# A change to a kernel

A Trainium2 kernel in Tile. Each change is traced through the code before it is run; then its result is given, and at the end why.

## The inputs

From the reference program:

~~~python
D_MODEL = 1024
BATCH = 1
SEQ = 256
DEPTH = 2
CHUNK = 64
Q_BLOCK = 128
LN_EPS = 1e-5
DEEPNORM_ALPHA = (2 * DEPTH) ** 0.25
DEEPNORM_BETA = (8 * DEPTH) ** -0.25
D_FF = 2816
FFN_RES = 0.5
H_A = 8
HD_A = 64
ROT_A = HD_A // 4
ROPE_THETA = 500000.0
A_W = H_A * 2 * HD_A
H_B = 16
P_B = 64
D_INNER = H_B * P_B
G_B = 2
N_B = 128
CONV_B = 4
CONV_DIM = D_INNER + 2 * G_B * N_B
H_C = 16
HD_C = 64
C_W = H_C * HD_C
N_BRANCH = 3
BR_W = 1024
_SEGMENTS = (A_W, A_W, A_W, D_INNER, CONV_DIM, H_B, C_W, C_W, C_W, N_BRANCH * D_MODEL)
SPLIT_POINTS = tuple(int(v) for v in np.cumsum(_SEGMENTS)[:-1])
N_IN = int(sum(_SEGMENTS))
DEPTH_2 = 1
D_MIX = D_MODEL
HEAD_DIM = 64
GDN_HEADS = (D_MIX // 2) // HEAD_DIM
GDN_WIDTH = GDN_HEADS * HEAD_DIM
CONV_K = 4
SWA_Q_HEADS = (D_MIX // 2) // HEAD_DIM
SWA_KV_HEADS = 2
SWA_GROUP = SWA_Q_HEADS // SWA_KV_HEADS
SWA_Q_WIDTH = SWA_Q_HEADS * HEAD_DIM
SWA_KV_WIDTH = SWA_KV_HEADS * HEAD_DIM
WINDOW = 128
BLOCK = 128
N_GROUPS = 4
def setup_inputs(seed=0):
    out = dict(first_inputs(seed))
    for name, value in second_inputs(seed + 1).items():
        if name != "x":
            out[name + "_2"] = value
    return out
def setup_inputs(seed=0):
    import zlib
    import numpy as np
    out = dict(_drawn_inputs(seed))
    spreads = {}
    factors = {'gate_bias': 8.0,
     'diff_lambda': 3.077,
     'diff_subln_g': 8.0,
     'ssm_conv_b': 7.289,
     'ssm_D': 8.0,
     'ssm_norm_g': 8.0,
     'b_ada_2': 4.749,
     'gdn_out_norm_2': 3.968,
     'q_norm_2': 8.0,
     'k_norm_2': 8.0,
     'sinks_2': 64.0,
     'b_group_2': 24.557,
     'b_router_2': 27.769}
    for name, (base, spread) in spreads.items():
        noise = np.random.default_rng([zlib.crc32(name.encode()), seed]).standard_normal(out[name].shape)
        drawn = base * np.exp(spread * noise) if base else spread * noise
        out[name] = jnp.asarray(drawn.astype(out[name].dtype))
    for name, factor in factors.items():
        out[name] = (out[name] * factor).astype(out[name].dtype)
    return out
~~~

## The kernel

This version passes the check below. Parts that the changes do not touch are left out, as marked.

~~~python
import math
from contextlib import ExitStack
import concourse.bass as bass
import concourse.tile as tile
from concourse import mybir
F32 = mybir.dt.float32
F32R = mybir.dt.float32r
BF16 = mybir.dt.bfloat16
I32 = mybir.dt.int32
AF = mybir.ActivationFunctionType
ALU = mybir.AluOpType
AX = mybir.AxisListType
PSUM = bass.MemoryType.PSUM
D = 1024
S = 256
NB = 2
KD = 8
# ... lines 18 to 36 left out
K_ID, K_U, K_SUF, K_NU, K_NONE, K_STR, K_CAU, K_CHK = (128 * i for i in range(8))
def constants():
    import numpy as np
    i = np.arange(128)
    a, b = i[:, None], i[None, :]
    chk = np.zeros((128, 128))
# ... lines 43 to 49 stand in the diff
    ], axis=1).astype(np.float32)
    inv = np.float32(500000.0) ** (-np.arange(8, dtype=np.float32) * np.float32(2.0) / np.float32(16))
    ang = np.arange(S, dtype=np.float32)[:, None] * inv[None, :]
    rope = np.concatenate([np.cos(ang), np.sin(ang)], axis=1).astype(np.float32)
    inv2 = np.float32(10000.0) ** (-np.arange(32, dtype=np.float32) / np.float32(32))
    row = np.concatenate([np.tile(np.concatenate([inv2, i]), (128, 1)), a], axis=1).astype(np.float32)
    return {"ctab": t, "rope": rope, "levels": np.concatenate(levels, axis=1).astype(np.float32),
            "crow": row}
class Net:
    def __init__(self, ctx, tc, I):
        self.tc, self.nc, self.I = tc, tc.nc, I
        nc = self.nc
        E = ctx.enter_context
        self.const = E(tc.tile_pool(name="const", bufs=1))
        self.raw_p = E(tc.tile_pool(name="raw_p", bufs=4))
        self.hi_p = E(tc.tile_pool(name="hi_p", bufs=5))
        self.lo_p = E(tc.tile_pool(name="lo_p", bufs=5))
        self.big = E(tc.tile_pool(name="big", bufs=14))
        self.route_p = E(tc.tile_pool(name="route_p", bufs=1))
        self.ln_p = E(tc.tile_pool(name="ln_p", bufs=1))
        self.small = E(tc.tile_pool(name="small", bufs=2))
        self.s2 = E(tc.tile_pool(name="s2", bufs=8))
        self.s1 = E(tc.tile_pool(name="s1", bufs=4))
        self.s0 = E(tc.tile_pool(name="s0", bufs=3))
        self.pj = E(tc.tile_pool(name="pj", bufs=3, space=PSUM))
        self.acc = E(tc.tile_pool(name="acc", bufs=5, space=PSUM))
        self.dram = E(tc.tile_pool(name="dram", bufs=1, space=bass.MemoryType.DRAM))
        self.items, self.active = [], []
    def setup(self):
        nc, I = self.nc, self.I
        T = self.const.tile([128, 3 * 128], F32, name="ctab")
        nc.sync.dma_start(T[:, 0:128], I["ctab"][:, 0:128])
        self.ident, self.U, self.SUF = (T[:, o:o + 128] for o in (K_ID, K_U, K_SUF))
# ... lines 83 to 87 left out
    def setup1(self):
        nc, I, T = self.nc, self.I, self.ctab
        nc.sync.dma_start(T[:, 128:384], I["ctab"][:, 128:384])
        T2 = self.t8([128, 1, 640], F32, "ctab2")[:, 0, :]
# ... lines 92 to 94 left out
        B = self.const.tile([128, 704], BF16, name="bmask")
# ... lines 96 to 108 left out
    def t8(self, shape, dt, name):
        t = self.big.tile([128, 2048], dt, name=name, tag="b8")
        n = shape[1] * shape[2]
        return t[:, :n].rearrange("p (a b) -> p a b", a=shape[1])
    def bank(self, shape, name="y", pj=False):
        t = self.pj.tile([128, 512], F32, name="ps", tag="ps") if pj else self.acc.tile([128, 512], F32, name=name, tag="y")
        n = 1
        for v in shape[1:]:
            n *= v
        t = t[:, :n]
        if len(shape) == 3:
            return t.rearrange("p (a b) -> p a b", a=shape[1])
        return t
    def sc(self, shape, dt, name, prv=False):
        n = 1
        for v in shape[1:]:
            n *= v
        if prv:
            t = self.s0.tile([128, 512], dt, name=name, tag="sp")
        elif n <= 256:
            t = self.s1.tile([128, 256], dt, name=name, tag="sh")
        else:
            t = self.s2.tile([128, 512], dt, name=name, tag="sc")
        t = t[:, :n]
        if len(shape) == 2:
            return t
        if len(shape) == 3:
            return t.rearrange("p (a b) -> p a b", a=shape[1])
        return t.rearrange("p (a b c) -> p a b c", a=shape[1], b=shape[2])
    def W(self, src, a, b, fn):
        self.items.append(("w", src, a, b, fn))
    def DO(self, fn):
        self.items.append(("do", fn))
    def GO(self, fn, name, n=1):
        self.items.append(("go", fn, name, n))
    def JOIN(self, *names):
        self.items.append(("join", names))
    def step(self, only=None):
        for c in list(self.active):
            if only is not None and c[2] not in only:
                continue
            for _ in range(c[1]):
                if next(c[0], self) is self:
                    self.active.remove(c)
                    break
    def execute(self, ahead=2):
        ws = [it for it in self.items if it[0] == "w"]
        loaded, nxt = [], 0
        for it in self.items:
            if it[0] == "do":
                it[1]()
            elif it[0] == "go":
                self.active.append((it[1](), it[3], it[2]))
            elif it[0] == "join":
                while any(c[2] in it[1] for c in self.active):
                    self.step(it[1])
            else:
                while nxt < len(ws) and len(loaded) <= ahead:
                    loaded.append(self.wload(*ws[nxt][1:4]))
                    nxt += 1
                it[4](*loaded.pop(0))
                self.step()
        while self.active:
            self.step()
    def wload(self, src, a, b):
        n = a * b
        raw = self.raw_p.tile([128, 1024], F32, name="raw", tag="raw")
        rv = raw[:, :n].rearrange("p (a b) -> p a b", a=a)
        srcs = src if isinstance(src, list) else [(slice(0, b), src)]
# ... lines 178 to 181 left out
        self.split(hi[:, :n], lo[:, :n], raw[:, :n])
        return (hi[:, :n].rearrange("p (a b) -> p a b", a=a), lo[:, :n].rearrange("p (a b) -> p a b", a=a))
    def mm3(self, out, ah, al, bh, bl, start, stop):
        mm = self.nc.tensor.matmul
        mm(out, ah, bh, start=start, stop=False)
        mm(out, ah, bl, start=False, stop=False)
        mm(out, al, bh, start=False, stop=stop)
    def split(self, hi, lo, src):
        self.nc.scalar.copy(hi, src)
        self.nc.vector.tensor_tensor(lo, src, hi.bitcast(F32), op=ALU.subtract)
    def split_s(self, hi, lo, src, scale):
        self.nc.scalar.activation(hi, src, AF.Copy if isinstance(scale, float) else AF.Identity, scale=scale)
        self.nc.vector.scalar_tensor_tensor(lo, src, scale, hi.bitcast(F32), op0=ALU.mult, op1=ALU.subtract)
# ... lines 195 to 198 left out
    def transposes(self, src, n=4):
        pt = self.bank([128, n, 128])
        for k in range(n):
            self.nc.tensor.transpose(pt[:, k, :], src[:, k * 128:(k + 1) * 128], self.ident)
        return pt
    def mm_tok(self, ys, tb, ah, al, wh, wl, start, stop):
        mm = self.nc.tensor.matmul
        t = slice(tb * 128, tb * 128 + 128)
        for j, y in enumerate(ys):
            c = slice(j * 512, min(j * 512 + 512, wh.shape[1]))
            mm(y, ah[:, t], wh[:, c], start=start, stop=False)
            mm(y, ah[:, t], wl[:, c], start=False, stop=False)
        for j, y in enumerate(ys):
            c = slice(j * 512, min(j * 512 + 512, wh.shape[1]))
            mm(y, al[:, t], wh[:, c], start=False, stop=stop)
    def tok(self, xT, w, c0, fn, n=512, lead=False):
        kn = 1024 // n
        parts = KD // kn
        st = {}
        def one(j, wh, wl, tb):
            xh, xl = xT()
            for q in range(kn):
                k = kn * j + q
                self.mm_tok([st["ys"][tb]], tb, xh[:, k, :], xl[:, k, :], wh[:, q, :], wl[:, q, :], k == 0, k == KD - 1)
        def tile(j):
            def run(wh, wl):
                if j == 0:
                    st["ys"] = [self.pj.tile([128, 512], F32, name="ps", tag="ps")[:, 0:n] for _ in range(NB)]
                    st["w"] = []
                st["w"].append((wh, wl))
                if lead:
                    if j == parts - 1:
                        for tb in range(NB):
                            for i, wt in enumerate(st["w"]):
                                one(i, *wt, tb)
                else:
                    for tb in range(NB):
                        one(j, wh, wl, tb)
                if j == parts - 1:
                    fn(*st["ys"])
            return run
        for j in range(parts):
            self.W(w[:, kn * j:kn * j + kn, c0:c0 + n], kn, n, tile(j))
    def fm(self, xT, w, c0, fn):
        st = {}
        def tile(j):
            def run(wh, wl):
                xh, xl = xT()
                if j == 0:
                    st["a"] = (wh, wl)
                    return
                ps = self.pj.tile([128, 512], F32, name="ps", tag="ps").rearrange("p (a b) -> p a b", a=2)
                for q in range(2):
                    c = slice(q * 128, q * 128 + 128)
                    for k in range(KD):
                        h, l = st["a"] if k < 4 else (wh, wl)
                        self.mm3(ps[:, q, :], h[:, k % 4, c], l[:, k % 4, c], xh[:, k, :], xl[:, k, :], k == 0, k == KD - 1)
                fn(ps)
            return run
        for j in range(2):
            self.W(w[:, 4 * j:4 * j + 4, c0:c0 + 256], 4, 256, tile(j))
    def narrow(self, xT, w, c0, fn):
        nc = self.nc
        def post(y):
            yield
            pd = self.bank([128, 2, 16])
            for tb in range(NB):
                nc.tensor.transpose(pd[:, tb, :], y[0:16, tb * 128:tb * 128 + 128], self.ident[0:16, 0:16])
            yield from fn(pd)
        def run(wh, wl):
            xh, xl = xT()
            ps = self.pj.tile([128, 512], F32, name="ps", tag="ps")[0:16, 0:S]
            for k in range(KD):
                self.mm3(ps, wh[:, k, :], wl[:, k, :], xh[:, k, :], xl[:, k, :], k == 0, k == KD - 1)
            y = self.sc([128, S], F32, "nar")
# ... lines 274 to 283 stand in the diff
                if k == 0:
                    st["ys"] = [[self.bank([128, 512]) for _ in range(2)] for _ in range(NB)]
                    st["w"] = []
                if k == max(kt - 10, 0) and pre is not None:
                    pre()
                if k < kt - last:
                    for tb in range(NB):
                        one(k, (wh, wl), tb)
                    return
                st["w"].append((wh, wl))
                if k == kt - 1:
                    for tb in range(NB):
                        for i, wt in enumerate(st["w"]):
                            one(kt - last + i, wt, tb)
# ... lines 298 to 304 stand in the diff
        def pre():
            t = self.t8([128, 2, D], F32, "lngb")
            for i, src in enumerate((g, b)):
                nc.sync.dma_start(t[:, i, :], src.rearrange("(o n) -> o n", o=1).broadcast_to([128, D]))
            st["gb"] = t
            st["x"] = self.t8([128, NB, D], F32, "x")
            if mod:
                st["m"] = self.modrows(0, 1, "gain1")
                st["h"] = self.t8([128, NB, D], F32, "h1")
        def fn(tb, ys):
            x = S_["x"][:, tb, :]
            sb = self.small.tile([128, 2, 6], F32, name="st", tag="st")
            for n in range(2):
                c = slice(n * 512, n * 512 + 512)
# ... lines 319 to 324 left out
            for n in range(2):
                c = slice(n * 512, n * 512 + 512)
                nc.vector.scalar_tensor_tensor(x[:, c], x[:, c], mv[:, 0:1], st["gb"][:, 0, c], op0=ALU.subtract, op1=ALU.mult)
# ... lines 328 to 334 left out
        return pre, fn
    def to_T(self, S_, x):
        xh = self.t8([128, KD, S], F32R, "xh")
        xl = self.t8([128, KD, S], F32R, "xl")
        for tb in range(NB):
            for j in range(2):
                pt = self.transposes(x[:, tb, j * 512:(j + 1) * 512])
                o = (slice(None), slice(4 * j, 4 * j + 4), slice(tb * 128, tb * 128 + 128))
                self.split(xh[o], xl[o], pt)
        S_["xT"] = (xh, xl)
    def ffn(self, S_, w_in, w_out, g, b, mod=False):
# ... lines 346 to 350 left out
        def h_tile(kk):
            if kk % 8 == 0:
                H[kk // 8] = (self.t8([128, KD, S], F32R, "hh"), self.t8([128, KD, S], F32R, "hl"))
            h, l = H[kk // 8]
            return h[:, kk % 8, :], l[:, kk % 8, :]
        def lead():
            st = {"w": []}
            def tile(j):
                def run(wh, wl):
                    st["w"].append((wh, wl))
                    if j < 3:
                        return
                    hs = []
                    for tb in range(NB):
                        t = slice(tb * 128, tb * 128 + 128)
                        xh, xl = xT()
                        ps = self.pj.tile([128, 512], F32, name="ps", tag="ps")
                        for s in range(2):
                            for k in range(KD):
                                h, l = st["w"][2 * s + k // 4]
                                self.mm3(ps[:, s * 256:(s + 1) * 256], xh[:, k, t], xl[:, k, t], h[:, k % 4, :], l[:, k % 4, :],
                                         k == 0, k == KD - 1)
                        sg = self.sc([128, 256], F32, "sg", True)
                        nc.scalar.activation(sg, ps[:, 0:256], AF.Silu)
                        nc.vector.scalar_tensor_tensor(sg, sg, 0.5, ps[:, 256:512], op0=ALU.mult, op1=ALU.mult)
                        hs.append(sg)
                    o = [h_tile(0), h_tile(1)]
                    def post():
                        for tb in range(NB):
                            t = slice(tb * 128, tb * 128 + 128)
                            pt = self.transposes(hs[tb], 2)
                            self.split(H[0][0][:, 0:2, t], H[0][1][:, 0:2, t], pt)
                        yield
                    self.active.append((post(), 1, "post"))
                return run
            for j in range(4):
                c0 = (j // 2) * D_FF
                self.W(win[:, 4 * (j % 2):4 * (j % 2) + 4, c0:c0 + 256], 4, 256, tile(j))
        def pair(f):
            st = {}
            def gate(ps):
                st["sg"] = sg = self.sc([128, 2, S], F32, "sg", True)
                nc.scalar.activation(sg, ps, AF.Silu)
            def up(ps):
# ... lines 395 to 400 left out
                self.split(h[:, k:k + 2, :], l[:, k:k + 2, :], sg)
# ... lines 402 to 406 left out
        pre, fn = self.finisher(S_, g, b, mod)
        self.outp(lambda k: (H[k // 8][0][:, k % 8, :], H[k // 8][1][:, k % 8, :]), wout, KF, fn, pre=pre)
    def columns(self, l, L):
        nc, I = self.nc, self.I
# ... lines 411 to 422 left out
        V = self.ln_p.tile([128, 3, 16], F32, name="ssmv", tag="ssmv")
# ... lines 424 to 428 left out
        C = self.ln_p.tile([128, 128], F32, name="cols", tag="cols")
# ... lines 430 to 441 left out
        nc.vector.tensor_reduce(ld, lp, axis=AX.X, op=ALU.add)
# ... lines 443 to 449 left out
    def mixer(self, S_, l, L):
        nc, I = self.nc, self.I
# ... lines 452 to 458 left out
        def values(name, n):
            def fn(*ps):
# ... lines 461 to 484 left out
        def zgate(n):
            def fn(*ps):
# ... lines 487 to 498 left out
        def gate(r):
# ... lines 500 to 502 left out
            def fn(ps, j):
# ... lines 504 to 508 left out
        def branch(r, o, i):
            wb = I["w_branch"][l, r].rearrange("(k p) n -> p k n", p=128)
            def fn(ps, j):
# ... lines 512 to 533 left out
        wo = I["w_mix_out"][l].rearrange("(k p) n -> p k n", p=128)
        pre, fn = self.finisher(S_, I["ln2_g"][l], I["ln2_b"][l])
# ... lines 536 to 619 left out
    def pipe(self, n, stages, rest, ready=None):
        for t in range(n + len(stages) - 1):
            while ready is not None and not ready(t):
                yield
            for i in reversed(range(len(stages))):
                if 0 <= t - i < n:
                    stages[i](t - i)
            for _ in range(rest):
                yield
    def softplus(self, out, x, n):
# ... lines 630 to 632 left out
        ts, tt = nc.vector.tensor_scalar, nc.vector.tensor_tensor
# ... lines 634 to 637 left out
        tt(s, e, a, op=ALU.mult)
        tt(s2, s, s, op=ALU.mult)
# ... lines 640 to 643 left out
        tt(a, a, s, op=ALU.mult)
        nc.vector.scalar_tensor_tensor(out, x, 0.0, a, op0=ALU.max, op1=ALU.add)
    def steps(self, L, pd):
        nc = self.nc
        V = L["V"]
# ... lines 649 to 664 left out
    def conv(self, L, j, ps):
# ... lines 666 to 676 left out
        dst = L["X"][f // 8][:, f % 8:f % 8 + 2, :]
        nc.scalar.activation(dst, a, AF.Tanh, scale=0.5)
        nc.vector.scalar_tensor_tensor(dst, dst, 1.0, a, op0=ALU.add, op1=ALU.mult)
    def mamba(self, L):
        nc = self.nc
        X, V, dt, dA, eb, zs = (L[k] for k in ("X", "V", "dt", "dA", "eb", "zs"))
# ... lines 683 to 698 left out
        P = {}
# ... lines 700 to 711 left out
        def s2(h):
# ... lines 713 to 715 left out
            py, e = P["y"], P.pop(("e", h))
# ... lines 717 to 752 left out
    def stick(self, L):
        nc = self.nc
        nu, none = self.NU[:, 0:128], self.NU[:, 128:129].to_broadcast([128, 128])
        P = {}
        flat = lambda a: a.rearrange("p a b -> p (a b)")
        def s1(t):
            qT, kT = L["qc"], L["kc"]
            p = slice(64 * (t % 2), 64 * (t % 2) + 64)
            A, B = self.bank([128, 2, S]), self.bank([128, 2, 128])
# ... lines 762 to 785 left out
        def s2(t):
# ... lines 787 to 791 left out
            A = self.bank([128, 2, S])
# ... lines 793 to 818 left out
    def setup2(self):
        nc, I = self.nc, self.I
# ... lines 821 to 832 left out
        V = self.const.tile([128, 192], F32, name="vec2")
# ... lines 834 to 842 left out
        nc.tensor.transpose(ps, R, self.ident)
        C = self.const.tile([128, 128], F32, name="cols2")
        nc.vector.tensor_copy(C, ps)
        nc.scalar.activation(C[:, 112:120], C[:, 112:120], AF.Silu)
        nc.vector.tensor_scalar(C[:, 120:121], C[:, 120:121], 0.5, None, op0=ALU.mult)
        self.c2 = C
# ... lines 849 to 852 left out
    def rope2(self, tabs):
        nc, I = self.nc, self.I
        P = self.sc([128, 2], I32, "pos")
# ... lines 856 to 878 left out
        for g in ("q_norm_2", "k_norm_2"):
            T = tabs[:, len(self.rot), :, :, :]
            gv = self.v2[g].rearrange("p (a b) -> p a b", a=2)
            for tb in range(NB):
                for i, x in enumerate((c, s)):
                    nc.vector.tensor_tensor(T[:, tb, i, :].rearrange("p (a b) -> p a b", a=2), gv,
                                            x[:, tb:tb + 1, :].to_broadcast([128, 2, 32]), op=ALU.mult)
            self.rot[g] = T
    def modulation(self):
        nc, I = self.nc, self.I
        w = I["w_ada_2"][0].rearrange("(k p) n -> p k n", p=128)
        M = self.const.tile([128, 48], F32, name="mod")
        for s in range(6):
            acc = self.t8([128, 1, 1024], F32, "macc")[:, 0, :]
            for k in range(KD):
                raw = self.raw_p.tile([128, 1024], F32, name="raw", tag="raw")
                nc.sync.dma_start(raw, w[:, k, s * 1024:(s + 1) * 1024])
                yield
                c = self.c2[:, 112 + k:113 + k]
                if k == 0:
                    nc.vector.tensor_scalar(acc, raw, c, None, op0=ALU.mult)
                else:
                    nc.vector.scalar_tensor_tensor(acc, raw, c, acc, op0=ALU.mult, op1=ALU.add)
# ... lines 902 to 905 left out
            nc.vector.tensor_tensor(M[:, 8 * s:8 * s + 8], pm, self.c2[:, 8 * s:8 * s + 8], op=ALU.add)
        for i, s in ((0, 1), (1, 4)):
            nc.vector.scalar_tensor_tensor(M[:, 8 * s:8 * s + 8], M[:, 8 * s:8 * s + 8], 1.0,
                                           self.c2[:, 48 + 8 * i:56 + 8 * i], op0=ALU.add, op1=ALU.mult)
        yield
        pt = self.bank([128, 128])
        nc.tensor.transpose(pt[0:48, :], M, self.ident)
# ... lines 913 to 916 left out
    def modrows(self, s0, s1, name):
        t = self.t8([128, 2, D], F32, name)
        for i, s in enumerate((s0, s1)):
            row = self.mod[8 * s:8 * s + 8, :].rearrange("(o f) p -> o (f p)", o=1)
            self.nc.sync.dma_start(t[:, i, :], row.broadcast_to([128, D]))
        return t
    def modnorm(self, x, G, out):
# ... lines 924 to 929 left out
        self.rsqrt(ss[:, 0:1], ss[:, 0:1], 1.0 / D, EPS2)
        for n in range(2):
            c = slice(n * 512, n * 512 + 512)
# ... lines 933 to 935 left out
    def block2(self, S_, us):
        nc, I = self.nc, self.I
        w = I["w_in_2"][0].rearrange("(k p) n -> p k n", p=128)
        xT = lambda: S_["xT"]
        B = {"done": set()}
        self.B = B
        def alloc():
            B["X"] = (self.t8([128, 8, S], F32, "gqk"), self.t8([128, 4, S], F32, "gv"))
            t = self.big.tile([128, 2048], F32, name="sqkv", tag="b8")
            B["QV"] = t[:, 0:1536].rearrange("p (t n) -> p t n", t=2)
# ... lines 946 to 955 stand in the diff
                nc.scalar.copy(B["QV"][:, tb, 0:512].rearrange("p (j a d) -> p a j d", a=2, j=4),
                               ps[tb].rearrange("p (a j d) -> p a j d", a=2, j=4))
        def kv_out(*ps):
            for tb in range(NB):
                nc.scalar.copy(B["QV"][:, tb, 512:768], ps[tb])
# ... lines 961 to 968 left out
        self.narrow(xT, w, 2048, lambda pd: self.gates(B, pd))
        for j in (2, 3, 0, 1, 4, 5):
            self.fm(xT, w, j * 256, lambda ps, j=j: self.conv2(B, j, ps))
            if j == 3:
                self.GO(lambda: self.gdn(B), name="gdn")
# ... lines 974 to 984 stand in the diff
        for q in range(2):
            f = 2 * j + q
            cw = lambda i: self.c2[:, 64 + i * 12 + f:65 + i * 12 + f]
            nc.scalar.activation(a[:, q, :], ps[:, q, :], AF.Copy, scale=cw(3))
            for d in range(1, 4):
                nc.vector.scalar_tensor_tensor(a[:, q, d:], ps[:, q, 0:S - d], cw(3 - d), a[:, q, d:],
                                               op0=ALU.mult, op1=ALU.add)
        f = 2 * j
        dst = B["X"][f // 8][:, f % 8:f % 8 + 2, :]
        nc.scalar.activation(dst, a, AF.Tanh, scale=0.5)
        nc.vector.scalar_tensor_tensor(dst, dst, 1.0, a, op0=ALU.add, op1=ALU.mult)
        B["done"].add(j)
    def gates(self, B, pd):
# ... lines 998 to 1000 left out
        nc.vector.tensor_tensor(g, pd[:, :, 0:8], self.v2["dt_bias_2"].rearrange("p (o h) -> p o h", o=1).to_broadcast([128, 2, 8]), op=ALU.add)
# ... lines 1002 to 1007 left out
        nc.vector.tensor_tensor(g, g, self.v2["a_log_2"].rearrange("p (o h) -> p o h", o=1).to_broadcast([128, 2, 8]), op=ALU.mult)
# ... lines 1009 to 1021 left out
        while not all(n in B["done"] for n in names):
            yield
    def gdn(self, B):
        nc = self.nc
        X = B["X"]
        heads = lambda a: a.rearrange("p (h d) -> p h d", h=8)
        wide = lambda a, n=8: a.rearrange("p (h o) -> p h o", o=1).to_broadcast([128, n, 64])
        qk = self.t8([128, NB, 1024], F32, "gqkt")
        vk = self.t8([128, 4, 512], F32, "gvk")
        vb, kb = vk[:, 0:2, :], vk[:, 2:4, :]
        T = [self.t8([128, 8, S], F32, "gqkT"), self.t8([128, 4, S], F32, "gkbT")]
        qT, kT, kbT = T[0][:, 0:4, :], T[0][:, 4:8, :], T[1]
        def back(tb, j, src):
            pt = self.transposes(src)
            nc.scalar.copy(T[j // 2][:, 4 * (j % 2):4 * (j % 2) + 4, tb * 128:tb * 128 + 128], pt)
        for j in (1, 0, 2):
            yield from self.need(B, "gates", 2 * j, 2 * j + 1)
            for tb in range(NB):
                t = slice(tb * 128, tb * 128 + 128)
                pt = self.bank([128, 4, 128])
                for k in range(4):
                    f = 4 * j + k
                    nc.tensor.transpose(pt[:, k, :], X[f // 8][:, f % 8, t], self.ident)
# ... lines 1045 to 1047 left out
                else:
# ... lines 1049 to 1051 left out
                    nc.vector.tensor_reduce(ss, heads(sq), axis=AX.X, op=ALU.add)
# ... lines 1053 to 1056 left out
                    if j == 1:
                        nc.vector.tensor_tensor(heads(kb[:, tb, :]), o, wide(B["beta"][:, tb, :]), op=ALU.mult)
                yield
            if j < 2:
                for tb in range(NB):
                    back(tb, j, qk[:, tb, j * 512:(j + 1) * 512])
                    if j == 1:
                        back(tb, 2, kb[:, tb, :])
                    yield
        g, nG, eG = B["g"], B["nG"], B["eG"]
        kd = self.sc([128, 512], F32, "kd")
        nc.vector.tensor_tensor(heads(kd), heads(qk[:, 0, 512:1024]), wide(eG[:, 1, :]), op=ALU.mult)
        AT = self.t8([128, 16, 128], F32, "gAT")
        MT = self.t8([128, 16, 128], F32, "gMT")
        for tb in range(NB):
            t = slice(tb * 128, tb * 128 + 128)
            for b in range(2):
                m0 = tb * 8 + b * 4
                p = slice(64 * b, 64 * b + 64)
                pl = self.bank([128, 4, 128])
                for i in range(4):
                    h = 2 * i + b
                    nc.tensor.matmul(pl[:, i, :], g[:, tb, h:h + 1].to_broadcast([128, 128]), self.U, start=True, stop=False)
# ... lines 1080 to 1084 left out
                    nc.tensor.matmul(pq[:, i, :], kT[p, i, t], qT[p, i, t], start=True, stop=True)
                for i in range(4):
                    h = 2 * i + b
                    nc.scalar.activation(AT[:, m0 + i, :], pl[:, i, :], AF.Exp, bias=nG[:, tb, h:h + 1])
                nc.vector.tensor_tensor(MT[:, m0:m0 + 4, :], AT[:, m0:m0 + 4, :], pk, op=ALU.mult)
                nc.vector.tensor_tensor(AT[:, m0:m0 + 4, :], AT[:, m0:m0 + 4, :], pq, op=ALU.mult)
                yield
        Xt = self.t8([128, 16, 128], F32, "gXt")
        yield from self.inverse(MT, Xt)
        pu = self.bank([128, 8, 64])
        for h in range(8):
            m = (h % 2) * 4 + h // 2
            nc.tensor.matmul(pu[:, h, :], Xt[:, m, :], vb[:, 0, h * 64:(h + 1) * 64], start=True, stop=True)
        v0 = self.sc([128, 512], F32, "v0")
        nc.scalar.copy(v0, pu.rearrange("p a b -> p (a b)"))
        yield
        pS = self.bank([128, 4, 64])
        for h in range(8):
            c = slice(h * 64, (h + 1) * 64)
            nc.tensor.matmul(pS[64 * (h % 2):64 * (h % 2) + 64, h // 2, :], kd[:, c], v0[:, c], start=True, stop=True)
        S1 = self.sc([128, 4, 64], F32, "S1")
        nc.scalar.copy(S1, pS)
        zs, O = B["zO"][:, 0:2, :], B["zO"][:, 2:4, :]
        yield from self.need(B, "z")
        def attn(tb, vv):
# ... lines 1110 to 1114 left out
            if tb == 0:
                nc.scalar.copy(O[:, 0, :], pf)
# ... lines 1117 to 1120 left out
            nc.scalar.activation(sq, O[:, tb, :], AF.Square)
            ss = self.small.tile([128, 8], F32, name="ss8", tag="ss8")
            nc.vector.tensor_reduce(ss, heads(sq), axis=AX.X, op=ALU.add)
            self.rsqrt(ss, ss, 1.0 / HD, EPS2)
            nc.vector.tensor_tensor(ov, ov, wide(ss), op=ALU.mult)
            nc.vector.tensor_tensor(O[:, tb, :], O[:, tb, :], zs[:, tb, :], op=ALU.mult)
# ... lines 1127 to 1134 stand in the diff
        for b in range(2):
            p = slice(64 * b, 64 * b + 64)
            pk = self.bank([128, 4, 64])
            pq = self.bank([128, 4, 64])
            for i in range(4):
                nc.tensor.matmul(pk[:, i, :], kbT[p, i, 128:256], S1[p, i, :], start=True, stop=True)
                nc.tensor.matmul(pq[:, i, :], qT[p, i, 128:256], S1[p, i, :], start=True, stop=True)
            e = eG[:, 0, :].rearrange("p (i b o) -> p i b o", b=2, o=1)[:, :, b, :].to_broadcast([128, 4, 64])
# ... lines 1143 to 1145 left out
        nc.vector.tensor_tensor(r1, vb[:, 1, :], r1, op=ALU.subtract)
# ... lines 1147 to 1149 left out
        for h in range(8):
            m = 8 + (h % 2) * 4 + h // 2
            nc.tensor.matmul(pu[:, h, :], Xt[:, m, :], r1[:, h * 64:(h + 1) * 64], start=True, stop=True)
        v1 = self.sc([128, 512], F32, "v1")
        nc.scalar.copy(v1, pu.rearrange("p a b -> p (a b)"))
        yield
        attn(1, v1)
        yield
# ... lines 1158 to 1215 stand in the diff
        heads = lambda a: a.rearrange("p (h d) -> p h d", h=n)
        tab = self.rot[gain][:, tb, :, :]
        sq = self.sc([128, w], F32, "sq2")
        nc.scalar.activation(sq, src, AF.Square)
        ss = self.small.tile([128, 8], F32, name="ss8b", tag="ss8b")[:, 0:n]
        nc.vector.tensor_reduce(ss, heads(sq), axis=AX.X, op=ALU.add)
        self.rsqrt(ss, ss, 1.0 / HD, EPS2)
        nc.vector.tensor_tensor(heads(src), heads(src), ss.rearrange("p (h o) -> p h o", o=1).to_broadcast([128, n, 64]), op=ALU.mult)
        c, s = (tab[:, i, :].rearrange("p (o d) -> p o d", o=1).to_broadcast([128, n, 64]) for i in range(2))
# ... lines 1225 to 1228 left out
        nc.vector.tensor_tensor(d4[:, :, 0, :], d4[:, :, 0, :], s4[:, :, 1, :], op=ALU.subtract)
        nc.vector.tensor_tensor(d4[:, :, 1, :], d4[:, :, 1, :], s4[:, :, 0, :], op=ALU.add)
    def swa(self, B):
        nc = self.nc
        QV = B["QV"]
        V = QV[:, :, 640:768]
        bank = lambda shape: self.bank(shape, pj=True)
        T = self.t8([128, 5, S], F32, "sqkT")
# ... lines 1237 to 1244 left out
        for tb in range(NB):
            t = slice(tb * 128, tb * 128 + 128)
            pt = bank([128, 4, 128])
            for j in range(4):
                nc.tensor.transpose(pt[:, j, :], QV[:, tb, j * 128:(j + 1) * 128], self.ident)
            nc.scalar.copy(T[:, 0:4, t], pt)
            pt = bank([128, 128])
            nc.tensor.transpose(pt, QV[:, tb, 512:640], self.ident)
            nc.scalar.copy(T[:, 4, t], pt)
# ... lines 1254 to 1256 left out
        P = {}
        def s1(h):
            b, j = h // 4, h % 4
            p = slice(64 * b, 64 * b + 64)
# ... lines 1261 to 1265 left out
            nc.vector.tensor_reduce(mx[:, 0:1], x[:, 0:128], axis=AX.X, op=ALU.max)
            nc.vector.tensor_reduce(mx[:, 1:2], x[:, 128:384], axis=AX.X, op=ALU.max)
# ... lines 1268 to 1276 left out
        def s2(h):
            pr, mx = P[h]
            pt = bank([128, 3, 128])
            for i in range(3):
                nc.tensor.transpose(pt[:, i, :], pr[:, i * 128:(i + 1) * 128], self.ident)
            wT = self.sc([128, 3, 128], F32, "wT")
            nc.scalar.copy(wT, pt)
            P[h] = (wT, mx)
        def s3(h):
            wT, mx = P.pop(h)
            b = h // 4
            po = bank([128, 2, 64])
            vc = slice(b * 64, b * 64 + 64)
            nc.tensor.matmul(po[:, 0, :], wT[:, 0, :], V[:, 0, vc], start=True, stop=True)
            nc.tensor.matmul(po[:, 1, :], wT[:, 1, :], V[:, 0, vc], start=True, stop=False)
            nc.tensor.matmul(po[:, 1, :], wT[:, 2, :], V[:, 1, vc], start=False, stop=True)
            for tb in range(NB):
                nc.vector.tensor_scalar(O[:, tb, h * 64:(h + 1) * 64], po[:, tb, :], mx[:, 2 + tb:3 + tb], None, op0=ALU.mult)
        yield from self.pipe(8, (s1, s2, s3), 1)
        for tb in range(NB):
            pt = bank([128, 4, 128])
# ... lines 1298 to 1305 stand in the diff
        def pre():
            B["gt"] = self.modrows(2, 5, "gates")
            B["G"] = self.modrows(3, 4, "gain2")
            B["h"] = self.t8([128, NB, D], F32, "h2")
            wr = self.hi_p.tile([128, 1024], F32, name="hi", tag="hi")[:, 0:288].rearrange("p (k n) -> p k n", k=KD)
            nc.sync.dma_start(wr[:, :, 0:4], I["w_group_2"][0].rearrange("(p k) n -> p k n", k=KD))
            nc.sync.dma_start(wr[:, :, 4:36], I["w_router_2"][0].rearrange("(p k) n -> p k n", k=KD))
            B["wr"] = wr
        def fn(tb, ys):
            x = S_["x"][:, tb, :]
            for n in range(2):
                c = slice(n * 512, n * 512 + 512)
# ... lines 1318 to 1320 left out
            h = B["h"][:, tb, :].rearrange("p (k q) -> p q k", k=KD)
            v = lambda a: a.rearrange("p (q k) -> p q k", k=KD)
            self.modnorm(x, B["G"], lambda n, t, s: (h[:, 64 * n:64 * n + 64, :], v(t), v(s)))
        return pre, fn
    def expert_gu(self, e):
        nc, I = self.nc, self.I
        ts = []
        for j in range(2):
            t = self.big.tile([128, 2048], F32, name="wgu", tag="b8").rearrange("p (k s n) -> p k s n", k=4, s=2)
            for s, nm in ((0, "w_gate_2"), (1, "w_up_2")):
                nc.sync.dma_start(t[:, :, s, :], I[nm][0, e].rearrange("(p k) n -> p k n", k=KD)[:, 4 * j:4 * j + 4, :])
            ts.append(t)
        return lambda k: [(slice(0, 512), ts[k // 4][:, k % 4, :, :].rearrange("p s n -> p (s n)"))]
    def expert_d(self, e):
        t = self.t8([128, 2, D], F32, "wd")
        self.nc.sync.dma_start(t, self.I["w_down_2"][0, e].rearrange("(p k) n -> p k n", k=2))
        return t
    def rows_of(self, nm, idx):
# ... lines 1339 to 1342 left out
        nc.gpsimd.indirect_dma_start(out=t, out_offset=None, in_=src, in_offset=bass.IndirectOffsetOnAxis(ap=idx, axis=0),
                                     bounds_check=32 * 128 - 1, oob_is_err=False)
        return t
    def extra_gu(self, idx):
        ts = [self.rows_of(nm, idx).rearrange("p (k n) -> p k n", k=KD) for nm in ("w_gate_2", "w_up_2")]
        return lambda k: [(slice(s * 256, s * 256 + 256), ts[s][:, k, :]) for s in range(2)]
    def extra_d(self, idx):
        return self.rows_of("w_down_2", idx).rearrange("p (k n) -> p k n", k=2)
    def route(self, B):
        nc, I = self.nc, self.I
        ts, tt, stt, red = nc.vector.tensor_scalar, nc.vector.tensor_tensor, nc.vector.scalar_tensor_tensor, nc.vector.tensor_reduce
        h = B["h"]
        hT = self.t8([128, KD, S], F32, "h2T")
        for tb in range(NB):
            for j in range(2):
                pt = self.transposes(h[:, tb, j * 512:(j + 1) * 512])
                o = hT[:, 4 * j:4 * j + 4, tb * 128:tb * 128 + 128]
                (nc.scalar.copy if j else nc.vector.tensor_copy)(o, pt)
        pr = self.bank([128, 2, 36])
        for tb in range(NB):
            for k in range(KD):
                nc.tensor.matmul(pr[:, tb, :], hT[:, k, tb * 128:tb * 128 + 128], B["wr"][:, k, :], start=k == 0, stop=k == KD - 1)
        B["t"] = []
        for tb in range(NB):
            th = self.raw_p.tile([128, 1024], F32R, name="raw", tag="raw")
            tl = self.raw_p.tile([128, 1024], F32R, name="raw", tag="raw")
            B["t"].append((th, tl))
        K = self.route_p
        R = self.t8([128, 2, 512], F32, "rt")
# ... lines 1372 to 1380 left out
        row = lambda a, n: a[:, 0:n].rearrange("p (o n) -> p o n", o=1).to_broadcast([128, 2, n])
        wide = lambda a, n: a.to_broadcast([128, 2, n])
        BIG = 64.0
        lg, el = new(4), new(32)
        tt(lg, pr[:, :, 0:4], row(self.v2["b_group_2"], 4), op=ALU.add)
        tt(el, pr[:, :, 4:36], row(self.v2["b_router_2"], 32), op=ALU.add)
        tmp, ix = new(8), new(1)
        def first_max(x, n, mx, out):
            red(mx, x, axis=AX.X, op=ALU.max)
            t = tmp[:, :, 0:n]
            tt(t, x, wide(mx, n), op=ALU.is_equal)
            ts(t, t, -BIG, BIG, op0=ALU.mult, op1=ALU.add)
            tt(t, t, row(self.iota, n), op=ALU.add)
            red(ix, t, axis=AX.X, op=ALU.min)
            tt(out, row(self.iota, n), wide(ix, n), op=ALU.is_equal)
        oh, m0, e4, pg = new(4), new(1), new(4), new(1)
        first_max(lg, 4, m0, oh)
        tt(e4, lg, wide(m0, 4), op=ALU.subtract)
        nc.scalar.activation(e4, e4, AF.Exp)
        red(pg, e4, axis=AX.X, op=ALU.add)
        g8, ig = new(4, 8), new(8)
        for tb in range(NB):
            tt(g8[:, tb, :, :], el[:, tb, :].rearrange("p (g e) -> p g e", g=4),
               oh[:, tb, :].rearrange("p (g o) -> p g o", o=1).to_broadcast([128, 4, 8]), op=ALU.mult)
            red(ig[:, tb, :], g8[:, tb, :, :].rearrange("p g e -> p e g"), axis=AX.X, op=ALU.add)
# ... lines 1406 to 1409 left out
        e2, c1, c2 = new(1), new(1), new(1)
        tt(e2, m2, m1, op=ALU.subtract)
# ... lines 1412 to 1414 left out
        tt(c2, c1, e2, op=ALU.mult)
        s1, s2, A = new(32), new(32), new(32)
# ... lines 1417 to 1422 left out
        tt(A, s1, s2, op=ALU.add)
# ... lines 1424 to 1490 left out
    def activate(self, u):
        nc = self.nc
        gu = u["gu"]
# ... lines 1494 to 1499 left out
        pt = self.bank([128, 4, 128])
# ... lines 1501 to 1575 left out
    def batch(self, B, b, us):
# ... lines 1577 to 1579 left out
        def places():
            P = pool.tile([128, 1024], F32R, name=tag, tag=tag).rearrange("p (t s) -> p t s", t=2)
# ... lines 1582 to 1591 left out
        def weights():
            P = st["P"]
# ... lines 1594 to 1604 left out
        def gather(k):
            P = st["P"]
# ... lines 1607 to 1615 left out
    def moe(self, S_, B, us, out):
# ... lines 1617 to 1631 left out
        todo = {}
# ... lines 1633 to 1696 left out
    def network(self, S_, out):
        I = self.I
# ... lines 1699 to 1718 left out
    def second(self, S_, out):
        us = [self.pair(j) for j in range(16)]
        self.block2(S_, us)
        self.DO(lambda: self.moe(S_, self.B, us, out))
def tile_kernel(ctx, tc, I, out):
    n = Net(ctx, tc, I)
    n.setup()
    S_ = {"x": n.t8([128, NB, D], F32, "x")}
# ... lines 1727 to 1748 left out
~~~

## The check

Each version is built for the chip and then run in the instruction-level simulator with its race detector on. The run must end, and the outputs must be finite and agree with the reference within bounds. A version can fail by a data race, a semaphore race, a deadlock, NaN or inf, wrong values, a read of memory that it has not written, or a refusal by the build. The simulator fills memory that was never written with NaN and refuses most reads of bytes that still belong to an earlier tile. Tile gives a tile its slot at its first write; tiles of one tag take their slots in the order in which the code first writes them, while other ready work may be reordered; a deadlock over slots is found when the kernel is built. The race detector takes semaphore waits and drains, with what follows from them, as order. Queue order serves between TensorE's matmuls and transposes, except in the row-tile case below; on another engine it does not order a compute instruction's write after an earlier compute instruction's read, whatever the distance. It also counts as data races, when nothing orders them, two engines on one PSUM bank and 32-partition quadrant, reads included; two matmuls from different row tiles of one tiling mode into one bank and quadrant; and two Pool instructions in which different Q7 cores both read or both write the same 16 partitions, the cores being counted from each operand's start partition. A wait on an engine's compute instruction covers its earlier compute instructions. Most reads of SBUF or PSUM bytes last written under another tensor's name are refused, padding included.

## Change 1, to the kernel above

~~~diff
--- before.py
+++ after.py
@@ -43,7 +43,7 @@
     chk[0, :64] = NEG
     up = np.where(b > a, NEG, 0.0)
     strict = np.where(a >= b, NEG, 0.0)
-    levels = [((a >> l) + 1 == (b >> l)) & ((b >> l) % 2 == 1) for l in range(7)]
+    levels = [((a >> l) + 1 == (b >> l)) & ((b >> l) % 2 == 1) for l in range(4, 7)] + [a // 16 % 2 == np.arange(2)[None, :]]
     t = np.concatenate([
         a == b, a <= b, a > b, -1.0 * (a > b), -np.ones((128, 128)),
         strict, np.where(a > b, NEG, 0.0), chk, up, strict, up,
@@ -274,10 +274,11 @@
             nc.scalar.copy(y[0:16, :], ps)
             self.active.append((post(y), 1, "narrow"))
         self.W(w[:, :, c0:c0 + 16], KD, 16, run)
-    def outp(self, aT, w, kt, fn, last=4, pre=None):
+    def outp(self, aT, w, kt, fn, last=4, pre=None, order=None, join={}):
         st = {}
+        order = order or range(kt)
         def one(k, wt, tb):
-            ah, al = aT(k)
+            ah, al = aT(order[k])
             self.mm_tok(st["ys"][tb], tb, ah, al, wt[0][:, 0, :], wt[1][:, 0, :], k == 0, k == kt - 1)
         def tile(k):
             def run(wh, wl):
@@ -298,7 +299,9 @@
                         fn(tb, st["ys"][tb])
             return run
         for k in range(kt):
-            self.W(w[:, k:k + 1, :], 1, D, tile(k))
+            if k in join:
+                self.JOIN(join[k])
+            self.W(w[:, order[k]:order[k] + 1, :], 1, D, tile(k))
     def finisher(self, S_, g, b, mod=False):
         nc = self.nc
         st = {}
@@ -946,10 +949,11 @@
             self.active.append((self.rope2(t[:, 1536:2048].rearrange("p (g t i d) -> p g t i d", g=2, t=2, i=2)), 1, "rope2"))
             B["zO"] = self.t8([128, 4, 512], F32, "gzo")
         self.DO(alloc)
-        def merged():
-            if "m" not in B:
-                B["m"] = (self.t8([128, KD, S], F32R, "mh"), self.t8([128, KD, S], F32R, "ml"))
-            return B["m"]
+        def merged(i):
+            if ("m", i) not in B:
+                t = self.t8([128, 8, S], F32R, "merged")
+                B["m", i] = (t[:, 0:4, :], t[:, 4:8, :])
+            return B["m", i]
         B["merged"] = merged
         def q_out(*ps):
             for tb in range(NB):
@@ -974,11 +978,12 @@
         self.tok(xT, w, 2576, kv_out, n=256)
         self.tok(xT, w, 1536, z_out)
         self.GO(lambda: self.swa(B), name="swa")
-        self.JOIN("gdn", "swa")
+        self.JOIN("swa")
         self.DO(lambda: us[0]["gu"]())
         wo = I["w_out_2"][0].rearrange("(k p) n -> p k n", p=128)
         pre, fn = self.gated(S_, B)
-        self.outp(lambda k: (B["m"][0][:, k, :], B["m"][1][:, k, :]), wo, KD, fn, pre=pre)
+        self.outp(lambda k: [a[:, k % 4, :] for a in B["m", k // 4]], wo, KD, fn, pre=pre, order=(4, 5, 6, 7, 0, 1, 2, 3),
+                  join={4: "gdn"})
     def conv2(self, B, j, ps):
         nc = self.nc
         a = self.sc([128, 2, S], F32, "cv", True)
@@ -1127,8 +1132,8 @@
         def put(tb):
             pt = self.transposes(O[:, tb, :])
             t = slice(tb * 128, tb * 128 + 128)
-            mh, ml = B["merged"]()
-            self.split_s(mh[:, 0:4, t], ml[:, 0:4, t], pt, self.c2[:, 120:121])
+            mh, ml = B["merged"](0)
+            self.split_s(mh[:, :, t], ml[:, :, t], pt, self.c2[:, 120:121])
         attn(0, v0)
         yield
         r1 = self.sc([128, 512], F32, "r1")
@@ -1158,58 +1163,79 @@
         put(1)
     def inverse(self, MT, Xt):
         nc = self.nc
+        tt = nc.vector.tensor_tensor
         X = self.t8([128, 16, 128], F32, "gX")
-        lv = self.raw_p.tile([128, 1024], F32, name="raw", tag="raw")[:, 0:896].rearrange("p (l n) -> p l n", l=7)
-        nc.sync.dma_start(lv, self.I["levels"].rearrange("p (l n) -> p l n", l=7))
-        CL = {}
-        def masked(l, j):
-            if l not in CL:
-                CL.clear()
-                CL[l] = self.t8([128, 16, 128], F32, "gC")
-            C = CL[l][:, j, :]
-            mk = lv[:, l, :].rearrange("p (o n) -> p o n", o=1).to_broadcast([128, 4, 128])
-            nc.gpsimd.tensor_tensor(C, MT[:, j, :], mk, op=ALU.mult)
-            return C
-        I4 = self.ident.rearrange("p (o n) -> p o n", o=1).to_broadcast([128, 4, 128])
+        lv = self.raw_p.tile([128, 1024], F32, name="raw", tag="raw")[:, 0:386]
+        nc.sync.dma_start(lv, self.I["levels"])
+        nc.gpsimd.memset(X, 0.0)
+        nc.gpsimd.memset(Xt, 0.0)
+        half = lv[:, 384:386]
+        A = self.sc([128, 512], F32, "sub")
+        for g in range(4):
+            p = slice(32 * g, 32 * g + 32)
+            tt(A[p, :].rearrange("p (i x m) -> p i x m", i=16, x=2), MT[p, :, p].rearrange("p m (x i) -> p i x m", x=2),
+               half[p, :].rearrange("p (o x u) -> p o x u", o=1, u=1).to_broadcast([32, 16, 2, 16]), op=ALU.mult)
+        yield
+        E = self.sc([128, 512], F32, "sub")
+        nc.vector.transpose(E, A)
+        F = self.sc([128, 16, 16], F32, "subm")
+        Ev = E.rearrange("p (i b j) -> p i b j", i=16, b=2)
+        nc.vector.scalar_tensor_tensor(F, Ev[:, :, 0, :], -1.0, Ev[:, :, 1, :], op0=ALU.mult, op1=ALU.subtract)
+        Z = self.sc([128, 256], F32, "subz")
+        nc.gpsimd.memset(Z, 0.0)
+        nc.gpsimd.memset(Z[:, 0:256:17], 1.0)
+        Z = Z.rearrange("p (c j) -> p c j", c=16)
+        for i in range(1, 16):
+            t = self.sc([128, i, i], F32, "subt")
+            tt(t, Z[:, 0:i, 0:i], F[:, i:i + 1, 0:i].to_broadcast([128, i, i]), op=ALU.mult)
+            nc.vector.tensor_reduce(Z[:, 0:i, i], t, axis=AX.X, op=ALU.add)
+            if i % 4 == 0:
+                yield
+        for dst, z, cp in ((Xt, Z.rearrange("p c j -> p j c"), nc.vector.tensor_copy), (X, Z, nc.scalar.copy)):
+            A = self.sc([128, 512], F32, "sub")
+            tt(A.rearrange("p (q b r) -> p q b r", q=16, b=2), z.rearrange("p q (o r) -> p q o r", o=1).to_broadcast([128, 16, 2, 16]),
+               half.rearrange("p (o b u) -> p o b u", o=1, u=1).to_broadcast([128, 16, 2, 16]), op=ALU.mult)
+            E = self.sc([128, 512], F32, "sub")
+            nc.vector.transpose(E, A)
+            for g in range(4):
+                p = slice(32 * g, 32 * g + 32)
+                cp(dst[p, :, p].rearrange("p m (x q) -> p q x m", x=2), E[p, :].rearrange("p (q x m) -> p q x m", q=16, x=2))
+        yield
         js = [slice(4 * q, 4 * q + 4) for q in range(4)]
-        C = {}
-        for q in range(4):
-            nc.vector.tensor_tensor(Xt[:, js[q], :], I4, masked(0, js[q]), op=ALU.subtract)
-        for q in range(4):
-            C[q] = masked(1, js[q])
-        yield
-        for q in range(4):
+        CL, Y = {}, {}
+        def masked(l):
+            CL[l] = self.t8([128, 16, 128], F32, "gC")
+            for j in js:
+                nc.gpsimd.tensor_tensor(CL[l][:, j, :], MT[:, j, :],
+                                        lv[:, l * 128:l * 128 + 128].rearrange("p (o n) -> p o n", o=1).to_broadcast([128, 4, 128]), op=ALU.mult)
+        def first(t):
+            l, q = t // 4, t % 4
+            if q == 0:
+                CL.pop(l - 1, None)
+                if l < 2:
+                    masked(l + 1)
+            py = self.bank([128, 4, 128])
+            for k in range(4):
+                nc.tensor.matmul(py[:, k, :], CL[l][:, 4 * q + k, :], X[:, 4 * q + k, :], start=True, stop=True)
+            Y[t] = self.sc([128, 4, 128], F32, "gY")
+            nc.scalar.copy(Y[t], py)
+        def second(t):
+            q = t % 4
+            pz = self.bank([128, 4, 128])
+            y = Y.pop(t)
+            for k in range(4):
+                nc.tensor.matmul(pz[:, k, :], y[:, k, :], Xt[:, 4 * q + k, :], start=True, stop=True)
+            tt(Xt[:, js[q], :], Xt[:, js[q], :], pz, op=ALU.subtract)
+        def third(t):
+            if t >= 8:
+                return
+            q = t % 4
             pt = self.bank([128, 4, 128])
             for k in range(4):
                 nc.tensor.transpose(pt[:, k, :], Xt[:, 4 * q + k, :], self.ident)
             nc.scalar.copy(X[:, js[q], :], pt)
-            yield
-        Y = {}
-        def first(l, q):
-            py = self.bank([128, 4, 128])
-            for k in range(4):
-                nc.tensor.matmul(py[:, k, :], C[q][:, k, :], X[:, 4 * q + k, :], start=True, stop=True)
-            Y[q] = self.sc([128, 4, 128], F32, "gY")
-            nc.scalar.copy(Y[q], py)
-            if l < 6:
-                C[q] = masked(l + 1, js[q])
-        def second(l, q):
-            if l < 6:
-                pz = self.bank([128, 4, 128])
-                for k in range(4):
-                    nc.tensor.matmul(pz[:, k, :], Xt[:, 4 * q + k, :], Y[q][:, k, :], start=True, stop=True)
-                nc.vector.tensor_tensor(X[:, js[q], :], X[:, js[q], :], pz, op=ALU.subtract)
-            pz = self.bank([128, 4, 128])
-            for k in range(4):
-                nc.tensor.matmul(pz[:, k, :], Y[q][:, k, :], Xt[:, 4 * q + k, :], start=True, stop=True)
-            nc.vector.tensor_tensor(Xt[:, js[q], :], Xt[:, js[q], :], pz, op=ALU.subtract)
-        todo = [(l, q) for l in range(1, 7) for q in range(4)]
-        first(*todo[0])
-        for a, b in zip(todo, todo[1:] + [None]):
-            if b is not None:
-                first(*b)
-            second(*a)
-            yield
+        masked(0)
+        yield from self.pipe(12, (first, second, third), 1)
     def rotate2(self, src, n, gain, tb):
         nc = self.nc
         w = n * 64
@@ -1298,8 +1324,8 @@
             for k in range(4):
                 nc.tensor.transpose(pt[:, k, :], O[:, tb, k * 128:(k + 1) * 128], self.ident)
             t = slice(tb * 128, tb * 128 + 128)
-            mh, ml = B["merged"]()
-            self.split(mh[:, 4:8, t], ml[:, 4:8, t], pt)
+            mh, ml = B["merged"](1)
+            self.split(mh[:, :, t], ml[:, :, t], pt)
             yield
     def gated(self, S_, B):
         nc, I = self.nc, self.I
~~~

### Trace

1. The diff in order:
 - `levels`: 7×128 columns become 3×128 (l = 4, 5, 6) plus 2 half-selector columns, 386 in all.
 - `outp`: new `order` and `join`; weight slices and `aT` are indexed through `order`.
 - `merged(i)`: two `b8` tiles, one per half of the K tiles, in place of mh and ml.
 - `block2`: joins only "swa" before `gu`; "gdn" is joined at k = 4 of `outp`.
 - `put` in `gdn` and the end of `swa` write their own merged tile.
 - `inverse`: 16×16 substitution on VectorE, then three block levels through `pipe`. Tags: `raw`, `b8` (gX, gC), `sc` (sub, gY), `sh` (subm, subz, subt), PSUM `y`.

2. Table. `a // 16 % 2 == np.arange(2)[None, :]` has shape [128, 2]. 384 + 2 = 386 fits the raw tile's 1024 columns, and `half` is columns 384:386, where half[p, x] is 1 if p lies in half x of its 32 partitions. This agrees.

3. Extraction. A[p, i, x, m] = MT[p, m, 32g+16x+i]·half[p, x]. Sizes 16·2·16 = 512; three free dims on every operand; inputs and output start on the same quadrant for each g. The four g write all 128 partitions, so the transpose reads nothing unwritten. The Trainium skill's VectorE page gives 32×32 blocks for the DVE transpose: E[32g+16x+m, 32i+s] = A[32g+s, i, x, m]. Partition (g, x, m) then has one 16×16 block of matrix m, with s = 16b+j nonzero only at b = x. `F` = −E0 − E1 = −M[i, j]. Are diagonal or wrong-side values of MT harmful? Only `F[:, i:i+1, 0:i]` is read, so j < i. The old masks also multiplied the wrong side by zero, so a non-finite value there would already have spoilt the old result.

4. Substitution. `Z` is zeroed, then `Z[:, 0:256:17]` is set to 1: the diagonal of 16×16. For i = 1, t is [128,1,1] and Z[0,1] = F[1,0]. For i = 8, Z[c,8] = Σ_{j<8} Z[c,j]F[8,j], c < 8. For i = 15, t holds 225 elements, under the 256 of `sh`. Z[c, j] is T[j, c], which is right for (I+M)⁻¹. The reduction is F32. Both memsets start at partition 0, so each Q7 core keeps its own partitions.

5. Return. For `Xt`, z[q, r] = Z[r, q]; A is spread by half, and after the transpose dst[32g+16b+r, m, 32g+16x+q] = z[q, r] where x = b, else 0. That gives Xt[r, q] = T[q, r]; with z = Z, X[r, q] = T[r, q]. All else is covered by the two full memsets. Shapes [32,16,2,16] match on both copy sides. Correct.

6. Levels. `first`: CᵀX; `second`: Yᵀ·Xt subtracted from Xt; this is Xt·C·Xt, the block inverse. `third` transposes Xt into X. In `pipe`, third(0) runs at t = 2 and first(4) needs X of q = 0 at t = 4; third(7) runs at t = 9, before first(11). Level 2 is t = 8..11, whose X is never needed again, so `if t >= 8: return` closes it. `masked(1)` comes at t = 0, `masked(2)` at t = 4; no level 3 is requested.

7. `outp`. Positions 0..3 take order 4..7, `B["m", 1]`, written by swa before its join ends. Positions 4..7 take order 0..3, `B["m", 0]`, written in `put`; the join at k = 4 precedes the read. `start` and `stop` use the position k. JOIN("gdn") gives the tuple that `execute` tests. Weights use the same `order[k]`. Other callers get `range(kt)`.

8. How far is gdn when outp starts? After the GO come 8 fm, 2 kv and 4 z items: 14 steps. Yields: j = 1 four, j = 0 four, j = 2 two, AT/MT four, 14 in all. JOIN("swa") steps only swa. So `inverse` begins in the step after k = 0, with yields after extraction, i = 4, 8, 12 on k = 0..3; the rest runs in JOIN("gdn").

9. PSUM `y` has 5 banks and `st["ys"]` holds 4 until k = 7. Can gdn finish on one? In the pipe py, pz and pt are each written and then read by one instruction, one after another. The tail loop has `pk` and `pq` interleaved. pq[0] must wait for a slot; the pk matmuls do not depend on pq, so ready work can go past it and the pk reader can free the bank. No printed instruction needs both banks at once; lines 1143 to 1145, which hold the readers, are left out, as is part of `attn`. VectorE may take at most one PSUM tensor input by the Trainium skill's PSUM page, so one instruction there cannot legally consume both. No cycle appears. Reuse across the 64-row tiles of b = 0 and b = 1 goes through the release of the slot.

10. `b8` has 14 slots. At k = 0: x, zO, vk, gqkT, gkbT, AT, MT, merged 1 = 8. `gu` adds 2 if it is one `expert_gu` (its body in `pair` is left out): 10. `gt` and `G` make 12; h2 is first written in `fn`. gX and gXt make 14. Is gC the fifteenth? Its first write is after the fourth inverse yield, hence after k = 3, and merged 1 is released by the k = 0..3 matmuls, which need nothing from gdn. So gC takes that slot. The second gC waits for the first, whose last readers first(0..3) need no later gC; likewise the third. merged 0 follows with X, MT and gC free. It fits exactly, with the unseen `gu` as the condition.

11. Other tags. `sh`: F, Z and t make 3 of 4; outp k = 0..3 prints none. `sc`: kd, A, E or one Y, within 8. `raw`: lv is 1 of 4 as before, and the loads beside it free themselves after the split. `hi_p`: wr plus the four kept tiles are 5 of 5, unchanged by the order. F and Z live across yields, which would matter only if the gate tiles sat in `sh`; their allocation is left out.

12. Weighing. Indices, transposes and algebra agree, and every new read has a writer first. The riskiest access is the first write of gC with 14 slots taken, closed by the release of merged 1 through positions 0..3 of `order=(4, 5, 6, 7, 0, 1, 2, 3)`. Next is gdn on one accumulator bank, closed by reuse in sequence. The main remaining danger would be a slot deadlock from unseen lines. The forecast is that the version passes.

Verdict before the run: it passes the check (chance of passing: 69 in 100).

### Result

The version deadlocked.

~~~text
DeadlockException: Deadlock detected!
Tile gXt_18844 (needed by I-18849, InstMemset from kernel.py::1171) is waiting for a slot of tag 'b8' of pool 'big' (bufs=14); all of that tag's slots are held by gAT_18342, gMT_18343, gX_18845, gain2_18825, gates_18822, gkbT_17871, gqkT_17870, gvk_17869, gzo_17532, wgu_18800, wgu_18803, wgu_18806, wgu_18809, x_17268.
If the tiles on a line above must be live at the same time, raise bufs= for their tag or give some of them another tag.
  line 1770, in kernel: with _tile.TileContext(nc) as tc:
~~~

## Trying a fix

Tag `b8` has 14 slots, and the message lists 14 holders while `gXt`, whose first write is the `InstMemset` at line 1171, waits. Step 10 names the unseen `gu` as its condition and counts two tiles for it. The message shows four, `wgu_18800` to `wgu_18809`. With `x`, gzo, gvk, gqkT, gkbT, gAT, gMT and gX that is 12, and `pre` adds `gates` and `gain2`. Every gdn holder is needed until after `gXt` exists, and the `wgu` tiles have no reader before `moe`, so nothing frees a slot. The change set this off by joining only "swa" ahead of `us[0]["gu"]()`; before it, gdn had finished by then. A repair has to keep those four tiles out until gdn is joined. Placing the call behind `outp` does so and keeps the late join; `gates` and `gain2` can stay.

~~~diff
--- before.py
+++ after.py
@@ -980,9 +980,9 @@
         self.GO(lambda: self.swa(B), name="swa")
         self.JOIN("swa")
-        self.DO(lambda: us[0]["gu"]())
         wo = I["w_out_2"][0].rearrange("(k p) n -> p k n", p=128)
         pre, fn = self.gated(S_, B)
         self.outp(lambda k: [a[:, k % 4, :] for a in B["m", k // 4]], wo, KD, fn, pre=pre, order=(4, 5, 6, 7, 0, 1, 2, 3),
                   join={4: "gdn"})
+        self.DO(lambda: us[0]["gu"]())
     def conv2(self, B, j, ps):
         nc = self.nc
~~~

With the four `wgu` tiles gone, `gXt` is holder 11. Merged 1 and two gC tiles bring the count to 14 at most; the third gC needs only merged 1 or the first gC released. After gdn, the weights find free slots, and `moe` still comes later. The remaining risks are a fault hidden behind this one: gdn on a single accumulator bank with unseen readers, or `sh` slots held by the gate tiles. Both seem less likely than a pass. Chance of passing: 72 in 100.

The patched version passed the check.

The run confirms that the slots suffice once `gu` comes later; the patched version was not run on a chip. That the `wgu` tiles have no reader before `moe` rests on left-out lines. The patch cures the fault for the check, giving up the prefetch beside `outp`. "A repair has to keep those four tiles out until gdn is joined" is too strict: after `inverse`, no printed line reads gX or gMT, so the four tiles might fit before the join.

## Why change 1 failed

The deciding rule, from the message and the check, is that a tile waits at its first write for a slot of its tag, and here no holder can release: `gates` and `gain2` serve `fn`, which waits for the last projection and so for `gdn`. In the original kernel `JOIN("gdn", "swa")` stood before both the prefetch and `outp`, which kept `gdn` apart from all six tiles.

On a chip. The build stops while the instructions are being ordered, so no program exists and nothing reaches a chip.

The trace in hindsight. Step 10 went wrong: "`gu` adds 2 if it is one `expert_gu`", then "It fits exactly". The condition was never tested. `us = [self.pair(j) for j in range(16)]` gives 16 pairs, and `new(32)` with `bounds_check=32 * 128 - 1` points to 32 experts. That is two experts per pair and, at two tiles each in `expert_gu`, four tiles.

Its own sum then reads 8 + 4 + 2 = 14 before gX and gXt, so 16; even without the released merged tile, 15. The step therefore asked about gC when gXt already lacked a slot. Step 12 repeated gC as the riskiest write, and laid the remaining slot danger to unseen lines although the printed pair count pointed to it. Step 8's timing holds: `gates` and `gain2` were already held when gXt waited.

To carry over. When a join is moved so that a prefetch runs beside a coroutine sharing its tag, count the slots at the coroutine's peak, with every prefetched tile that is freed only after the coroutine ends. Test an assumed tile count against the loop bounds that are printed.
